# A change to a kernel

A Trainium2 kernel in raw Bass. Each change is traced through the code before it is run; then its result is given, and at the end why.

## The inputs

From the reference program:

~~~python
D_MODEL = 1024
BATCH = 1
SEQ = 512
DEPTH = 2
DEC_BATCH = 8
DEC_SEQ = 1
PAST_LEN = 4096
PAGE_SIZE = 128
MIX_WIDTH = D_MODEL
A_WIDTH = MIX_WIDTH // 2
B_WIDTH = MIX_WIDTH - A_WIDTH
HEAD_DIM = 128
A_HEADS = A_WIDTH // HEAD_DIM
B_HEADS = B_WIDTH // HEAD_DIM
CONV_W = 4
CHUNK = 64
ROPE_BASE = 10000.0
EPS = 1e-6
L2_EPS = 1e-6
FF_RAW = -(-8 * D_MODEL // 3)
D_FF = -(-FF_RAW // 256) * 256
IN_SIZES = (3 * A_WIDTH, A_WIDTH, A_HEADS, A_HEADS, B_WIDTH, B_WIDTH, B_WIDTH, B_WIDTH)
IN_WIDTH = sum(IN_SIZES)
kernel_name = "hybrid_gdn_retention_decoder_step"
_drawn_inputs = setup_inputs
def setup_inputs(seed: int = 0) -> dict:
    key = jax.random.key(seed)
    ks = jax.random.split(key, 20)
    f32 = jnp.float32
    nrm = lambda k, s, sc: jax.random.normal(k, s, f32) * sc
    return {
        "x_prompt": nrm(ks[0], (BATCH, SEQ, D_MODEL), 1.0),
        "x_sample": nrm(ks[1], (DEC_BATCH, DEC_SEQ, D_MODEL), 1.0),
        "state_conv": nrm(ks[2], (DEPTH, DEC_BATCH, CONV_W - 1, 3 * A_WIDTH), 1.0),
        "state_gdn": nrm(ks[3], (DEPTH, DEC_BATCH, A_HEADS, HEAD_DIM, HEAD_DIM), 0.5),
        "state_ret": nrm(ks[4], (DEPTH, DEC_BATCH, B_HEADS, HEAD_DIM, HEAD_DIM), 1.0),
        "w_in": nrm(ks[5], (DEPTH, D_MODEL, IN_WIDTH), D_MODEL ** -0.5),
        "conv_w": nrm(ks[6], (DEPTH, CONV_W, 3 * A_WIDTH), CONV_W ** -0.5),
        "a_log": jnp.log(jax.random.uniform(ks[7], (DEPTH, A_HEADS), f32, 1.0, 16.0)),
        "dt_bias": nrm(ks[8], (DEPTH, A_HEADS), 0.1),
        "gdn_norm_w": 1.0 + nrm(ks[9], (DEPTH, HEAD_DIM), 0.02),
        "ret_norm_w": 1.0 + nrm(ks[10], (DEPTH, HEAD_DIM), 0.02),
        "w_out": nrm(ks[11], (DEPTH, MIX_WIDTH, D_MODEL), MIX_WIDTH ** -0.5),
        "norm_mix_pre": 1.0 + nrm(ks[12], (DEPTH, D_MODEL), 0.02),
        "norm_mix_post": 1.0 + nrm(ks[13], (DEPTH, D_MODEL), 0.02),
        "norm_ffn_pre": 1.0 + nrm(ks[14], (DEPTH, D_MODEL), 0.02),
        "norm_ffn_post": 1.0 + nrm(ks[15], (DEPTH, D_MODEL), 0.02),
        "w_gate_up": nrm(ks[16], (DEPTH, D_MODEL, 2 * D_FF), D_MODEL ** -0.5),
        "w_down": nrm(ks[17], (DEPTH, D_FF, D_MODEL), D_FF ** -0.5),
    }
def setup_inputs(seed=0):
    import zlib
    import numpy as np
    out = dict(_drawn_inputs(seed))
    spreads = {}
    factors = {}
    for name, (base, spread) in spreads.items():
        noise = np.random.default_rng([zlib.crc32(name.encode()), seed]).standard_normal(out[name].shape)
        drawn = base * np.exp(spread * noise) if base else spread * noise
        out[name] = __import__('jax').numpy.asarray(drawn.astype(out[name].dtype))
    for name, factor in factors.items():
        out[name] = (out[name] * factor).astype(out[name].dtype)
    return out
~~~

## The kernel

This version passes the check below. Parts that the changes do not touch are left out, as marked.

~~~python
import math
import concourse.bass as bass
import numpy as np
from concourse import mybir
from contextlib import ExitStack
def trunk(nc, xT, w_slabs, w_ba, w_rows, dt_bias, a_log, conv_hist, state_gdn, state_ret, c_f32, c_rope,
          c_mask, yT, conv_tail, gdn_prompt, ret_prompt, gdn_sample, ret_sample, a_tmp, x_tmp):
    fp32 = mybir.dt.float32
    fp32r = mybir.dt.float32r
    bf16 = mybir.dt.bfloat16
    ALU = mybir.AluOpType
    ACT = mybir.ActivationFunctionType
    P = 128
    KT = 8
    H = 4
# ... lines 16 to 18 left out
    FT = 22
    DEPTH = w_slabs.shape[0]
    SLABS = w_slabs.shape[1]
    D = KT * P
# ... lines 23 to 26 left out
    HC = HALF + NBH
# ... lines 28 to 30 left out
    EPS = 1e-6
# ... lines 32 to 34 left out
    NS, NW = 2, 3
    S_OR, S_OG, S_GU, S_DN = 32, 36, 40, 84
    T_OR, T_OG, T_GU, T_DN, TILES = 32, 40, 48, 92, 100
    assert SLABS == S_DN + KT * FT // 8
    C_ID, C_ONE, C_LE, C_GT = 0, P, 2 * P, 3 * P
# ... lines 40 to 47 left out
    R_MPRE, R_MPOST, R_FPRE, R_FPOST = 0, KT, 2 * KT, 3 * KT
    R_CONV = 4 * KT
    R_GN = R_CONV + CW * QKV
    R_RN = R_GN + 1
    NR = R_RN + 1
# ... lines 53 to 57 left out
    with ctx:
# ... lines 59 to 62 left out
        hT = sb("hT", [P, KT, 2, HC])
# ... lines 64 to 66 left out
        Wh = sb("Wh", [P, NW, KT, P], fp32r)
        Wl = sb("Wl", [P, NW, KT, P], fp32r)
        Xh = sb("Xh", [P, KT, 2, HC], fp32r)
        wba = sb("wba", [P, DEPTH, KT, 2 * H])
        wb2 = sb("wb2", [P, KT, 4 * H], fp32r)
        prm = sb("prm", [P, DEPTH, NR])
        histT = sb("histT", [P, DEPTH, QKV, NB, CW - 1])
        rb = sb("rb", [P, 2, HC])
        sqb = sb("sqb", [P, 2, 2 * HC])
# ... lines 76 to 111 left out
        HF = 2 * HC
# ... lines 113 to 120 left out
        Xl = at("Xl", XL0, 0, [P, KT, 2, HC], fp32r)
        fT = at("fT", XL0, 0, [P, KT, 2, HC])
        rope = at("rope", RP0, 0, [P, 2, 2, HC])
        dst = at("dst", RP0, 0, [P, 2, 4, P])
        upd = at("upd", UP0, 0, [P, 2, HC])
        ss = at("ss", UP0, 0, [P, 2, HC])
# ... lines 127 to 167 left out
        S = at("S", A0, o, [P, H, P])
# ... lines 169 to 172 left out
        actH = at("actH", A0, 0, [P, FT, 2, HC], fp32r)
        actL = at("actL", A0, FT * HF, [P, FT, 2, HC], fp32r)
# ... lines 175 to 180 left out
        PS = ctx.enter_context(nc.psum_tensor("PS", [P, 8, 512], fp32))
        def bank4(i):
            return PS[:, i, :].rearrange("p (h n) -> p h n", h=H)
        def pj(slot):
            return PS[:, 2 * slot:2 * slot + 2, 0:HC]
        B_BA, B_G, B_ST, B_SD, B_DR, B_DG, B_QK, B_DN = 0, 64, 96, 128, 192, 224, 288, 352
        ident = cf[:, C_ID:C_ID + P]
        ones = cf[:, C_ONE:C_ONE + P]
# ... lines 189 to 191 left out
        sqh = sqb[:].rearrange("p s (a n) -> p s a n", a=2)
# ... lines 193 to 196 left out
        def mT(k):
            return mT0[:, k] if k < H else mT1[:, k - H]
# ... lines 199 to 204 left out
        def flat2(ap):
            return ap.rearrange("p a b -> p (a b)")
# ... lines 207 to 209 left out
            return i // 2, slice((i % 2) * P, (i % 2 + 1) * P)
        names = (
# ... lines 212 to 225 stand in the diff
            "dve_step act_step pool_step").split()
        s = {n: sem(n) for n in names}
        class Steps:
# ... lines 229 to 234 left out
                self.n += 1
                ins.then_inc(self.own, 1)
# ... lines 237 to 242 stand in the diff
                last = 8 * (n - S_DN) + 7
                if (last + 1) % FT:
                    eng.wait_ge(s["slab_part"], l * 20 + (n - S_DN - (n - S_DN > 10)) + 1)
                    return
                t = T_DN + last // FT
            elif n >= S_GU:
                t = n - S_GU + T_GU
            elif n >= S_OR:
                t = T_OR + 2 * (n - S_OR) + 1
            else:
# ... lines 253 to 258 stand in the diff
                l, n = divmod(G, SLABS)
                if G >= NS:
                    sp.wait_ge(s["lo_split"], G - NS + 1)
                sp.dma_start(stage[:, G % NS], w_slabs[l, n].rearrange("p (k n) -> p k n", k=KT)).then_inc(s[f"slab{G % NS}_loaded"], 16)
            def x_part(i):
                sp.dma_start(hT[:, 2 * i:2 * i + 2], xT[:, 2 * i:2 * i + 2]).then_inc(s[f"x{i}_loaded"], 16)
            x_part(0)
            sp.dma_start(prm[:], w_rows).then_inc(s["row_loaded"], 16)
            slab(0)
            sp.dma_start(cf[:], c_f32).then_inc(s["const_loaded"], 16)
# ... lines 269 to 279 left out
            for l in range(DEPTH):
                for n in range(SLABS):
# ... lines 282 to 293 left out
                    if n == 28:
                        sp.wait_ge(s["xq_stored"], (l + 1) * 32)
                        sp.wait_ge(s["x_zeroed"], (l + 1) * 2)
                        for i, x in enumerate((Xinv, XT)):
                            for d in range(NBK):
                                r = slice(d * BL, (d + 1) * BL)
                                sp.dma_start(x[r, :, :, r].rearrange("p c h j -> p (c h) j"), x_tmp[l, i, :, d].rearrange("c r j -> r c j")).then_inc(s["x_loaded"], 16)
                    if n == 42:
                        sp.wait_ge(s["silu_done"], (l + 1) * QKV)
                        sp.dma_start(conv_tail[l], tailT[:]).then_inc(s["tail_stored"], 16)
                    if n == 44:
                        sp.wait_ge(s["s_ready"], (l + 1) * NC)
                        sp.dma_start(gdn_prompt[l], S[:]).then_inc(s["state_stored"], 16)
                        sp.wait_ge(s["srf_ready"], l + 1)
# ... lines 308 to 321 stand in the diff
                w = (u // 2 + H) % (2 * H) if reading else u // 2
                src = (state_gdn if w < H else state_ret)[l, w % H, :, 4 * (u % 2):4 * (u % 2) + 4, :]
                n = l * 16 + (u // 2) + (0 if reading else 8)
                pool.dma_start(dst[:, u % 2], src).then_inc(s[f"dst{u % 2}_loaded"], 16)
            def store_state(l, u):
                w = u // 2
                pool.wait_ge(s["dst_new"], l * 16 + u + 1)
                to = (gdn_sample if w < H else ret_sample)[l, w % H, :, 4 * (u % 2):4 * (u % 2) + 4, :]
                pool.dma_start(to, dst[:, u % 2]).then_inc(s[f"dst{u % 2}_stored"], 16)
# ... lines 331 to 389 left out
        def _(pe):
            mm, tr = nc.tensor.matmul, nc.tensor.transpose
            pe.wait_ge(s["const_loaded"], 32)
            def mm6(slot, ws, pos, xh, xl, first, last):
                for w, x in ((Wh, xh), (Wh, xl), (Wl, xh)):
# ... lines 395 to 428 stand in the diff
                        t, j = divmod(at_step[0], KT)
                        at_step[0] += 1
# ... lines 431 to 434 left out
                        if j == KT - 1:
                            ins.then_inc(s["tile_done"], 1)
                def out_tiles(i0, i1, s0, t0, k0):
                    for i in range(i0, i1):
                        if i % 2 == 0:
                            wait_slab(l, s0 + i // 2)
                        wait_tile(l, t0 + i)
                        for j in range(H):
                            ins = mm6(i % 2, (l * SLABS + s0 + i // 2) % NW, (i % 2) * H + j, Xh[:, k0 + j], Xl[:, k0 + j], j == 0, j == H - 1)
                        ins.then_inc(s["tile_done"], 1)
                def ret_a(c):
# ... lines 446 to 452 stand in the diff
                    cs = slice(c * P, (c + 1) * P)
                    for h in range(H):
# ... lines 455 to 459 left out
                    ins.then_inc(s["rtr_mm"], 1)
                def ret_b(c):
                    cs = slice(c * P, (c + 1) * P)
                    pe.wait_ge(s["rk_ready"], l * NC + c + 1)
# ... lines 464 to 578 left out
                def products(c):
# ... lines 580 to 587 left out
                        pe.wait_ge(s["decode_read"], l + 1)
                    cs = slice(c * P, (c + 1) * P)
# ... lines 590 to 596 stand in the diff
                        mm(PS[0:4 * H, 6 + a, 0:HC], wb2[:, j, :], Xh[:, j, a, :], start=j == 0, stop=False)
                        ins = mm(PS[0:2 * H, 6 + a, 0:HC], wb2[:, j, 0:2 * H], Xl[:, j, a, :], start=False, stop=j == KT - 1)
                ins.then_inc(s["ba_done"], 1)
                proj(3 * KT)
                pe.wait_ge(s["badiag_ready"], l + 1)
                for c in range(NC):
                    mm(PS[:, 7, B_BA + c * 2 * H:B_BA + (c + 1) * 2 * H], ba16[:, c // 2, (c % 2) * P:(c % 2 + 1) * P], cf[0:4 * H, C_E8:C_E8 + 2 * H], start=True, stop=True)
                mm(PS[:, 6, 0:NB * 2 * H], cf[0:4 * H, C_ONE:C_ONE + P], bad[:].rearrange("a b n -> a (b n)"), start=True, stop=True).then_inc(s["bad_done"], 1)
# ... lines 605 to 727 left out
                out_tiles(5, 7, S_OR, T_OR, H)
                pe.wait_ge(s["cat_done"], l * NC + NC - 1)
                out_rows(NC - 1)
# ... lines 731 to 746 stand in the diff
                        ins = tr(PS[0:3 * H * NB, 6, (2 * i + group) * P:(2 * i + group + 1) * P], flat2(kv[:, group]).bitcast(fp32), ident)
                ins.then_inc(s["row_T"], 1)
                for i in range(2, 2 * FT):
                    wait_slab(l, S_GU + i)
                    wait_tile(l, T_GU + i)
                    for j in range(KT):
                        ins = mm6(i % 2, (l * SLABS + S_GU + i) % NW, j, Xh[:, j], Xl[:, j], j == 0, j == KT - 1)
# ... lines 754 to 760 stand in the diff
                        if b % 8 == 0:
                            wait_slab(l, S_DN + b // 8)
                        if i == 0:
                            pe.wait_ge(s["act_ready"], l * FT + j + 1)
                        ins = mm6(i % 2, (l * SLABS + S_DN + b // 8) % NW, b % 8, actH[:, j], actL[:, j], j == 0, j == FT - 1)
                        if j == FT - 1:
# ... lines 767 to 773 stand in the diff
            step = Steps(act, s["act_step"])
            def exp_tables():
                nc.scalar.preload_act_table_set("natural_log_exp_and_others")
            def silu_tables():
                nc.scalar.preload_act_table_set("silu_and_others")
            def hi(G):
                if G < DEPTH * SLABS:
                    act.wait_ge(s[f"slab{G % NS}_loaded"], (G // NS + 1) * 16)
                    if G >= NW:
                        wait_free(act, G - NW)
# ... lines 784 to 827 stand in the diff
                def ret_rows(c):
                    act.wait_ge(s["rod_mm"], l * NC + c + 1)
                    A(oR[:, c], bank4(5), ACT.Copy).then_inc(s["oR_ready"], 1)
                    act.wait_ge(s["oR_ready"], l * NC + c + 1)
                    for h in range(H):
                        ins = A(dump[:, h, :], oR[:, c, h, :], ACT.Square, accum_out=nrR[:, 0, c * H + h:c * H + h + 1])
                    ins.then_inc(s["oRsq_ready"], 1)
                def first_tap(j):
                    u, row = j % 2, R_CONV + conv_row(j)
                    act.wait_ge(s["raw_ready"], l * QKV + j + 1)
                    if j >= 2:
                        act.wait_ge(s["silu_done"], l * QKV + j - 1)
                    A(conv[:, u], raw[:, u, 0:CONV_N], ACT.Copy, scale=prm[:, l, row:row + 1]).then_inc(s["tap_ready"], 1)
                def silu_tile(j):
# ... lines 842 to 845 left out
                    to = (kT, vT, qT)[j // H][:, j % H, :]
# ... lines 847 to 967 left out
                dec_h = Xh[:, 0:H].rearrange("p k a n -> p (k a) n")[:, :, HALF:HC]
                A(dec_h, gatesZ[:].rearrange("p h a n -> p (h a) n")[:, :, HALF:HC], ACT.Copy).then_inc(s["dcath_ready"], 1)
# ... lines 970 to 986 stand in the diff
                    act.wait_ge(s["tile_free0"], (T0 + T_GU + 2 * j) // 2 + 1)
                    A(gp[:], gp[:], ACT.Silu).then_inc(s["gate_silu"], 1)
                    hi(G0 + S_GU + 2 * j + 1 + NW)
# ... lines 990 to 1002 stand in the diff
            step = Steps(dve, s["dve_step"])
            def sig(ins, name, count):
                ins.then_inc(s[name], 1)
                dve.wait_ge(s[name], count)
            def lo(G):
                if G < DEPTH * SLABS:
                    dve.wait_ge(s["hi_split"], G + 1)
                    V.tensor_tensor(Wl[:, G % NW], stage[:, G % NS], Wh[:, G % NW].bitcast(fp32), ALU.subtract).then_inc(s["lo_split"], 1)
            for l in range(DEPTH):
                G0, T0 = l * SLABS, l * TILES
                def done(t):
                    dve.wait_ge(s["tile_done"], T0 + t + 1)
                def freed(ins, t):
# ... lines 1016 to 1034 stand in the diff
                    dve.wait_ge(s["ba_loaded"], 16)
                    dve.wait_ge(s["const_loaded"], 32)
# ... lines 1037 to 1043 stand in the diff
                    if r:
                        sig(ins, "rope_scaled", l + 1)
# ... lines 1046 to 1068 left out
                def conv_tile(t, between=None):
                    j, u = (t - 12 if t < 16 else t - 16), t % 2
                    row = R_CONV + conv_row(j)
# ... lines 1072 to 1079 left out
                    sig(V.tensor_copy(win[:, :, 0:CW - 1], histT[:, l, j]), "raw_ready", l * QKV + j + 1)
# ... lines 1081 to 1190 left out
                        V.scalar_tensor_tensor(gs[:], ga[:, :, H:2 * H], -1.0, ga[:, :, H:2 * H], ALU.mult, ALU.max).then_inc(s["gate_pre"], 1)
# ... lines 1192 to 1340 left out
                lo(G0 + S_OR + NW + 2)
                gate_cat(NC - 1)
                out_half(6)
                rest_cat(NC - 1)
# ... lines 1345 to 1363 stand in the diff
                    cols = C_E3 + (u // 2 % H) * NB + (u % 2) * 4
                    n = 3 * H * NB
                    V.tensor_tensor(vblks[u % 2], vrows[:, u // 8, :].unsqueeze(1).to_broadcast([n, 4, P]), cf[0:n, cols:cols + 4].unsqueeze(2).to_broadcast([n, 4, P]), ALU.mult).then_inc(s["vblk_ready"], 1)
                def new_state(u):
# ... lines 1368 to 1370 left out
                    to = dst[:, half]
                    if w < H:
                        for i in range(4):
                            b = 4 * half + i
                            ins = V.scalar_tensor_tensor(to[:, i, :], to[:, i, :], adec[:, b, w:w + 1], PS[:, 4 + half, i * P:(i + 1) * P], ALU.mult, ALU.add)
# ... lines 1376 to 1382 stand in the diff
                    dve.wait_ge(s["act_a"], l * FT + j)
                    freed(V.tensor_tensor(gp[:], pj(0), rb[:], ALU.mult), t)
                    lo(G0 + S_GU + 2 * j + NW)
# ... lines 1386 to 1392 left out
                    dve.wait_ge(s["act_ready"], l * FT + j)
                    freed(V.tensor_tensor(up[:], pj(1), rb[:], ALU.mult), t + 1)
                    evacuated(t + 1)
                    dve.wait_ge(s["gate_silu"], l * FT + j + 1)
# ... lines 1397 to 1400 left out
                    if 1 <= j < 16:
                        value_block(j)
# ... lines 1403 to 1422 stand in the diff
    gamma = 1.0 - 2.0 ** (-5.0 - np.arange(heads))
# ... lines 1424 to 1434 left out
    pos = np.concatenate([tok[:seq // 2], new, tok[seq // 2:], new])
# ... lines 1436 to 1448 left out
    H, out = heads, []
# ... lines 1450 to 1455 left out
        for k0 in (H, 0):
# ... lines 1457 to 1466 left out
def kernel(**inputs):
# ... lines 1468 to 1472 left out
    def add(name, a):
        arrays[name] = np.ascontiguousarray(a)
        args.append(nc.dram_tensor(name, a.shape, mybir.dt.from_np(a.dtype), kind="ExternalInput").ap())
    ins = {n: np.asarray(a) for n, a in inputs.items()}
# ... lines 1477 to 1479 left out
    P, H, kt, half = dim, heads, d // dim, seq // 2
# ... lines 1481 to 1506 left out
        args.append(nc.dram_tensor(name, shape, mybir.dt.float32, kind="Internal").ap())
# ... lines 1508 to 1522 left out
~~~

## The check

Each version is built for the chip and then run in the instruction-level simulator with its race detector on. The run must end, and the outputs must be finite and agree with the reference within bounds. A version can fail by a data race, a semaphore race, a deadlock, NaN or inf, wrong values, a read of memory that it has not written, or a refusal by the build. The simulator fills memory that was never written with NaN and refuses most reads of bytes that still belong to an earlier tile.

## Change 1, to the kernel above

~~~diff
--- before.py
+++ after.py
@@ -212,14 +212,14 @@
             "const_loaded row_loaded ba_loaded hist_loaded adt_loaded rope_loaded rope_reloaded x0_loaded x1_loaded x2_loaded "
             "x3_loaded slab0_loaded slab1_loaded dst0_loaded dst1_loaded dst0_stored dst1_stored tail_stored "
             "state_stored y_stored a_stored a_loaded xq_stored x_loaded "
-            "tile_done slab_part x_sums norm_sum ba_done bad_done gst_done rtr_mm rod_mm v_T k_T st_mm sd_mm "
+            "tile_done half_done slab_part x_sums norm_sum ba_done bad_done gst_done rtr_mm rod_mm v_T k_T st_mm sd_mm "
             "dr_mm dec_mm aT_T kq_mm tO_T y_mm x_mm w_mm vn_mm qs_mm ds_mm o_mm oT_T dsum_mm row_T outer_mm kk_mm "
-            "tile_free0 tile_free1 lo_split h_ready x_ready sq_added wba_ready raw_ready rope_scaled badiag_ready gate_pre "
+            "tile_free0 tile_free1 half_free lo_split h_ready x_ready sq_added wba_ready raw_ready rope_scaled badiag_ready gate_pre "
             "g_ready conv_done rv_ready rs_ready bv_ready dkin_ready prod_ready mt_ready a_ready xq_ready pt_ready onR_ready "
             "catR_done catDR_ready catD_ready dsq_ready dcat_ready decode_read y_ready x_new s_ready o_ready osum_ready "
             "on_ready cat_done catX_ready catRX_ready m_ready rows_ready vblk_ready dst_new act_a act_ready c1_ready "
             "k3_ready nrR_pre srf_ready gate_up "
-            "hi_split sq_ready rb_ready xh_ready gate_exp eg_ready rk_ready oR_ready oRsq_ready gB_ready silu_done sqk_ready tap_ready kst_ready "
+            "hi_split sq_ready xsq_ready rb_ready xh_ready gate_exp eg_ready rk_ready oR_ready oRsq_ready gB_ready silu_done sqk_ready tap_ready kst_ready "
             "kt_ready stat_exp dk_ready nrR_ready gZ_ready wT_ready vn_ready osq_ready orms_ready cath_ready "
             "catRh_ready drms_ready dcath_ready gate_silu ah_ready f_ready "
             "x_zeroed mtk_ready kc_ready kd_ready s_decayed "
@@ -237,6 +237,21 @@
             def need(self):
                 if self.n:
                     self.eng.wait_ge(self.own, self.n)
+        HN = 2 * KT
+        SPLIT = KT - 2 + 1
+        def nth(l, n, k, a):
+            if n == 3 or n == 0 and l == 0 or n == 1 and k < 2:
+                return 2 * k + a + 1
+            if n == 1:
+                return 4 + a * (KT - 2) + k - 1
+            return a * KT + k + 1
+        def nth_added(n, k, a):
+            if n == 1 and k >= 2:
+                return 4 + a * (KT - 3) + k - 1
+            return 2 * k + a + 1
+        def nth_norm(l, n):
+            return (l * 2 + n // 2) * HN
+        ADDED = HN - 2
         def wait_free(eng, G):
             l, n = divmod(G, SLABS)
             if n >= S_DN:
@@ -253,6 +268,7 @@
                 t = n
             eng.wait_ge(s["tile_done"], l * TILES + t + 1)
         block = ctx.enter_context(nc.Block())
+        Y_PARTS = [(0, 0, 4), (0, 4, 8), (1, 0, 3), (1, 3, 6), (1, 6, 8)]
         @block.sync
         def _(sp):
             def slab(G):
@@ -308,14 +324,14 @@
                         sp.dma_start(ret_prompt[l], Sr[:]).then_inc(s["state_stored"], 16)
                     if l * SLABS + n >= 2:
                         slab(l * SLABS + n)
-            for k in range(KT):
-                sp.wait_ge(s["h_ready"], (DEPTH - 1) * 2 * KT + KT + k + 1)
-                sp.dma_start(yT[:, k], hT[:, k]).then_inc(s["y_stored"], 16)
+            for a, k0, k1 in Y_PARTS:
+                sp.wait_ge(s["h_ready"], nth_norm(DEPTH - 1, 3) + a * KT + k1)
+                sp.dma_start(yT[:, k0:k1, a], hT[:, k0:k1, a]).then_inc(s["y_stored"], 16)
             sp.wait_ge(s["tail_stored"], DEPTH * 16)
             sp.wait_ge(s["state_stored"], DEPTH * 32)
             for a in range(2):
                 sp.wait_ge(s[f"dst{a}_stored"], 16 * DEPTH * 8)
-            sp.wait_ge(s["y_stored"], 16 * KT)
+            sp.wait_ge(s["y_stored"], 16 * len(Y_PARTS))
         @block.gpsimd
         def _(pool):
             def load_state(l, u, reading):
@@ -395,34 +411,58 @@
                     for a in range(2):
                         ins = mm(PS[:, 2 * slot + a, 0:HC], w[:, ws, pos, :], x[:, a, :], start=first and w is Wh and x is xh, stop=last and w is Wl)
                 return ins
+            def mm3(slot, a, ws, pos, xh, xl, first, last):
+                for w, x in ((Wh, xh), (Wh, xl), (Wl, xh)):
+                    ins = mm(PS[:, 2 * slot + a, 0:HC], w[:, ws, pos, :], x[:, a, :], start=first and w is Wh and x is xh, stop=last and w is Wl)
+                return ins
             def wait_tile(l, t):
                 T_ = l * TILES + t
                 if T_ >= 2:
                     pe.wait_ge(s[f"tile_free{t % 2}"], T_ // 2)
             def wait_slab(l, n):
                 pe.wait_ge(s["lo_split"], l * SLABS + n + 1)
-            def add_sums(l, n, k):
-                pe.wait_ge(s["sq_ready"], (l * 4 + n) * KT + k + 1)
-                for a in range(2):
-                    ins = mm(PS[:, 4 + a, 0:HC], ones, sqh[:, k % 2, a, :], start=k == 0, stop=k == KT - 1)
-                ins.then_inc(s["x_sums"], 1)
-            def norm_sum(l, n):
-                pe.wait_ge(s["sq_added"], (l * 2 + n // 2 + 1) * KT)
-                for a in range(2):
-                    ins = mm(PS[:, 4 + a, 0:HC], ones, ss[:, a, :], start=True, stop=True)
-                ins.then_inc(s["norm_sum"], 1)
+            def add_sums(l, n, k, a):
+                pe.wait_ge(s["xsq_ready"], nth_norm(l, n) + nth(l, n, k, a))
+                mm(PS[:, 4 + a, 0:HC], ones, sqh[:, k % 2, a, :], start=k == 0, stop=k == KT - 1).then_inc(s["x_sums"], 1)
+            def norm_sum(l, n, a):
+                pe.wait_ge(s["sq_added"], (l * 2 + n // 2) * ADDED + nth_added(n, KT - 2, a))
+                mm(PS[:, 4 + a, 0:HC], ones, ss[:, a, :], start=True, stop=False)
+                pe.wait_ge(s["sq_ready"], nth_norm(l, n) + nth(l, n, KT - 1, a))
+                mm(PS[:, 4 + a, 0:HC], ones, sqh[:, 1, a, :], start=False, stop=True).then_inc(s["norm_sum"], 1)
             for l in range(DEPTH):
-                def first_two(n, n0, t0):
+                def first_two():
                     for u in range(2):
-                        wait_slab(l, n0 + u)
-                        wait_tile(l, t0 + u)
+                        wait_slab(l, u)
                     for k in range(KT):
-                        pe.wait_ge(s["x_ready"], l * 2 * KT + (KT if n else 0) + k + 1)
+                        pe.wait_ge(s["x_ready"], 2 * k + 2)
                         for u in range(2):
-                            ins = mm6(u, (l * SLABS + n0 + u) % NW, k, Xh[:, k], Xl[:, k], k == 0, k == KT - 1)
+                            ins = mm6(u, u, k, Xh[:, k], Xl[:, k], k == 0, k == KT - 1)
                             if k == KT - 1:
                                 ins.then_inc(s["tile_done"], 1)
-                        add_sums(l, n, k)
+                        for a in range(2):
+                            add_sums(l, 0, k, a)
+                def first_halves(n, n0, t0):
+                    for a in range(2):
+                        for k in range(KT):
+                            pe.wait_ge(s["x_ready"], nth_norm(l, n) + nth(l, n, k, a))
+                            if k:
+                                add_sums(l, n, k, a)
+                            for u in range(2):
+                                if k == 0 and a == 0:
+                                    wait_slab(l, n0 + u)
+                                    if n == 0 and u == 0:
+                                        wait_tile(l, t0)
+                                    else:
+                                        pe.wait_ge(s["half_free"], l * SPLIT + (SPLIT - 2 + u if n else 0))
+                                if k == 0 and a == 1:
+                                    wait_tile(l, t0 + u)
+                                ins = mm3(u, a, (l * SLABS + n0 + u) % NW, k, Xh[:, k], Xl[:, k], k == 0, k == KT - 1)
+                                if k == KT - 1 and a == 1:
+                                    ins.then_inc(s["tile_done"], 1)
+                            if k == 0:
+                                add_sums(l, n, k, a)
+                            if a == 0 and k == 3:
+                                norm_sum(l if n else l - 1, 1 if n else 3, 1)
                 at_step = [2 * KT]
                 def proj(steps):
                     for _ in range(steps):
@@ -446,7 +486,7 @@
                     if c == 0:
                         for a in range(2):
                             pe.wait_ge(s[f"tile_free{a}"], l * TILES // 2 + 6)
-                        pe.wait_ge(s["rb_ready"], l * 4 + 1)
+                        pe.wait_ge(s["rb_ready"], (l * 4 + 1) * 2)
                     else:
                         pe.wait_ge(s["rs_ready"], l * NC + c)
                         pe.wait_ge(s["oR_ready"], l * NC + c)
@@ -590,7 +630,10 @@
                     for h in range(H):
                         ins = mm(PS[:, 4 + c, h * P:(h + 1) * P], kT[:, h, cs], qT[:, h, cs], start=True, stop=True)
                     ins.then_inc(s["kq_mm"], 1)
-                first_two(0, 0, 0)
+                if l == 0:
+                    first_two()
+                else:
+                    first_halves(0, 0, 0)
                 pe.wait_ge(s["wba_ready"], l + 1)
                 for a in range(2):
                     for j in range(KT):
@@ -731,16 +774,28 @@
                 out_tiles(7, 8, S_OR, T_OR, H)
                 pe.wait_ge(s["catX_ready"], (l + 1) * NC)
                 pe.wait_ge(s["dcat_ready"], l + 1)
-                out_tiles(0, KT, S_OG, T_OG, 0)
-                norm_sum(l, 1)
+                out_tiles(0, 2, S_OG, T_OG, 0)
+                for a in range(2):
+                    for i in range(2, KT):
+                        if a == 0 and i % 2 == 0:
+                            wait_slab(l, S_OG + i // 2)
+                        if a == 0 and i >= 4:
+                            pe.wait_ge(s["half_free"], l * SPLIT + i - 3)
+                        else:
+                            wait_tile(l, T_OG + i)
+                        for j in range(H):
+                            ins = mm3(i % 2, a, (l * SLABS + S_OG + i // 2) % NW, (i % 2) * H + j, Xh[:, j], Xl[:, j], j == 0, j == H - 1)
+                        ins.then_inc(s["tile_done" if a else "half_done"], 1)
+                        if a and i == 3:
+                            norm_sum(l, 1, 0)
                 def outer(u):
                     pe.wait_ge(s["vblk_ready"], l * 16 + u + 1)
                     if u >= 2:
                         pe.wait_ge(s["dst_new"], l * 16 + u - 1)
                     elif u == 0:
-                        pe.wait_ge(s["rb_ready"], l * 4 + 3)
+                        pe.wait_ge(s["rb_ready"], (l * 4 + 3) * 2)
                     mm(PS[:, 4 + u % 2, :], krows[:, u // 8, :], vblks[u % 2].rearrange("p a n -> p (a n)"), start=True, stop=True).then_inc(s["outer_mm"], 1)
-                first_two(2, S_GU, T_GU)
+                first_halves(2, S_GU, T_GU)
                 pe.wait_ge(s["k3_ready"], l + 1)
                 for i, kv in enumerate((k3, v3)):
                     for group in range(2):
@@ -754,7 +809,7 @@
                     ins.then_inc(s["tile_done"], 1)
                     if i >= 4 and i % 2 == 0 and i < 36:
                         outer((i - 4) // 2)
-                for i in range(KT):
+                for i in range(KT - 1):
                     wait_tile(l, T_DN + i)
                     for j in range(FT):
                         b = i * FT + j
@@ -767,7 +822,24 @@
                             ins.then_inc(s["tile_done"], 1)
                         elif b % 8 == 7:
                             ins.then_inc(s["slab_part"], 1)
-                norm_sum(l, 3)
+                i = KT - 1
+                wait_tile(l, T_DN + i)
+                for a in range(2):
+                    for j in range(FT):
+                        b = i * FT + j
+                        if a == 0 and b % 8 == 0:
+                            wait_slab(l, S_DN + b // 8)
+                        ins = mm3(i % 2, a, (l * SLABS + S_DN + b // 8) % NW, b % 8, actH[:, j], actL[:, j], j == 0, j == FT - 1)
+                        if a == 0 and j == FT - 1:
+                            ins.then_inc(s["half_done"], 1)
+                        elif a and j == FT - 1:
+                            ins.then_inc(s["tile_done"], 1)
+                        elif a and b % 8 == 7:
+                            ins.then_inc(s["slab_part"], 1)
+                        if a and j == 7:
+                            norm_sum(l, 3, 0)
+                if l + 1 == DEPTH:
+                    norm_sum(l, 3, 1)
         @block.scalar
         def _(act):
             A = nc.scalar.activation
@@ -784,44 +856,54 @@
                     A(Wh[:, G % NW], stage[:, G % NS], ACT.Copy).then_inc(s["hi_split"], 1)
             for l in range(DEPTH):
                 G0, T0 = l * SLABS, l * TILES
-                def square(n, k, src):
+                def square(n, k, src, a=None, l=l):
+                    h = 0 if a is None else a
                     if n % 2 == 0:
                         if k >= 2:
-                            act.wait_ge(s["x_sums"], l * 2 * KT + (n // 2) * KT + k - 1)
-                        else:
-                            act.wait_ge(s["sq_added"], l * 2 * KT + (n // 2) * KT)
+                            act.wait_ge(s["x_sums"], nth_norm(l, n) + nth(l, n, k - 2, 1 if a is None else a))
+                        elif l or n:
+                            m, o = (l, 1) if n else (l - 1, 3)
+                            if k == 0:
+                                act.wait_ge(s["sq_added"], (m * 2 + o // 2) * ADDED + nth_added(o, KT - 2, h))
+                            else:
+                                act.wait_ge(s["norm_sum"], (m * 2 + o // 2) * 2 + h + 1)
                     else:
                         if k >= 2:
-                            act.wait_ge(s["sq_added"], (l * 2 + n // 2) * KT + k - 1)
+                            act.wait_ge(s["sq_added"], (l * 2 + n // 2) * ADDED + nth_added(n, k - 2, 1 if a is None else a))
                         elif n == 1:
                             act.wait_ge(s["st_mm"], (l + 1) * 2 * H)
                         else:
-                            act.wait_ge(s["x_sums"], (l + 1) * 2 * KT)
-                    A(sqh[:, k % 2], src, ACT.Square).then_inc(s["sq_ready"], 1)
-                def root_mean(n):
+                            act.wait_ge(s["x_sums"], nth_norm(l, n) + HN)
+                    to = sqh[:, k % 2] if a is None else sqh[:, k % 2, a]
+                    A(to, src, ACT.Square).then_inc(s["sq_ready" if n % 2 else "xsq_ready"], 2 if a is None else 1)
+                def root_mean(n, a, l=l):
+                    T0 = l * TILES
                     if n % 2 == 0:
-                        act.wait_ge(s["x_sums"], l * 2 * KT + (n // 2) * KT + KT)
-                    else:
-                        act.wait_ge(s["norm_sum"], l * 2 + n // 2 + 1)
-                        for a in range(2):
-                            act.wait_ge(s[f"tile_free{a}"], (T0 + (32 if n == 1 else T_DN)) // 2)
-                    step(A(rb[:], PS[:, 4:6, 0:HC], ACT.Ln, scale=1.0 / D, bias=EPS))
-                    A(rb[:], rb[:], ACT.Exp, scale=-0.5).then_inc(s["rb_ready"], 1)
-                exp_tables()
-                for k in range(KT):
-                    if l == 0:
-                        if k == 0:
-                            act.wait_ge(s["row_loaded"], 16)
+                        act.wait_ge(s["x_sums"], nth_norm(l, n) + nth(l, n, KT - 1, a))
+                    else:
+                        act.wait_ge(s["norm_sum"], (l * 2 + n // 2) * 2 + a + 1)
+                        for u in range(2):
+                            act.wait_ge(s[f"tile_free{u}"], (T0 + (32 if n == 1 else T_DN)) // 2)
+                    step(A(rb[:, a], PS[:, 4 + a, 0:HC], ACT.Ln, scale=1.0 / D, bias=EPS))
+                    A(rb[:, a], rb[:, a], ACT.Exp, scale=-0.5).then_inc(s["rb_ready"], 1)
+                def round_x(n, k, a, l=l):
+                    act.wait_ge(s["h_ready"], nth_norm(l, n) - HN + a * KT + k + 1)
+                    if n == 0 and k == 0 and a == 0:
+                        act.wait_ge(s["tile_done"], (l - 1) * TILES + T_DN)
+                    row = (R_FPRE if n else R_MPRE) + k
+                    A(Xh[:, k, a], hT[:, k, a], ACT.Copy, scale=prm[:, l, row:row + 1]).then_inc(s["xh_ready"], 1)
+                    square(n, k, hT[:, k, a], a, l)
+                if l == 0:
+                    exp_tables()
+                    act.wait_ge(s["row_loaded"], 16)
+                    for k in range(KT):
                         act.wait_ge(s[f"x{k // 2}_loaded"], 16)
-                    else:
-                        act.wait_ge(s["h_ready"], l * 2 * KT - KT + k + 1)
-                    if l and k == 0:
-                        act.wait_ge(s["tile_done"], T0 - TILES + T_DN)
-                    A(Xh[:, k], hT[:, k], ACT.Copy, scale=prm[:, l, R_MPRE + k:R_MPRE + k + 1]).then_inc(s["xh_ready"], 1)
-                    square(0, k, hT[:, k])
-                    if l == 0 and k < 3:
-                        hi(k)
-                root_mean(0)
+                        A(Xh[:, k], hT[:, k], ACT.Copy, scale=prm[:, l, R_MPRE + k:R_MPRE + k + 1]).then_inc(s["xh_ready"], 2)
+                        square(0, k, hT[:, k])
+                        if k < 3:
+                            hi(k)
+                    root_mean(0, 0)
+                    root_mean(0, 1)
                 def ret_copy(c):
                     act.wait_ge(s["rtr_mm"], l * NC + c + 1)
                     A(T[:, 0], bank4(4), ACT.Copy).then_inc(s["rk_ready"], 1)
@@ -970,17 +1052,40 @@
                 hi(G0 + S_OR + NW + 2)
                 round_cat(NC - 1)
                 hi(G0 + S_OR + NW + 3)
+                for k in range(2):
+                    if k:
+                        hi(G0 + S_OG + NW)
+                    act.wait_ge(s[f"tile_free{k}"], (T0 + T_OG + k) // 2 + 1)
+                    square(1, k, mT(k))
+                for k in range(2, KT):
+                    act.wait_ge(s["half_free"], l * SPLIT + k - 1)
+                    square(1, k, mT(k)[:, 0], 0)
+                def square_out(k):
+                    act.wait_ge(s[f"tile_free{k % 2}"], (T0 + T_OG + k) // 2 + 1)
+                    square(1, k, mT(k)[:, 1], 1)
+                square_out(2)
+                square_out(3)
+                root_mean(1, 0)
+                hi(G0 + S_OG + NW + 1)
+                square_out(4)
+                round_x(2, 0, 0)
+                square_out(5)
+                hi(G0 + S_OG + NW + 2)
+                round_x(2, 1, 0)
+                square_out(6)
+                round_x(2, 2, 0)
+                square_out(7)
+                hi(G0 + S_OG + NW + 3)
+                for k in range(3, 5):
+                    round_x(2, k, 0)
+                root_mean(1, 1)
+                for k in range(5, KT):
+                    round_x(2, k, 0)
                 for k in range(KT):
-                    if k % 2:
-                        hi(G0 + S_OG + NW + k // 2)
-                    act.wait_ge(s[f"tile_free{k % 2}"], (T0 + T_OG + k) // 2 + 1)
-                    square(1, k, mT(k))
-                root_mean(1)
-                for k in range(KT):
-                    act.wait_ge(s["h_ready"], l * 2 * KT + k + 1)
-                    A(Xh[:, k], hT[:, k], ACT.Copy, scale=prm[:, l, R_FPRE + k:R_FPRE + k + 1]).then_inc(s["xh_ready"], 1)
-                    square(2, k, hT[:, k])
-                root_mean(2)
+                    round_x(2, k, 1)
+                    if k == 3:
+                        root_mean(2, 0)
+                root_mean(2, 1)
                 silu_tables()
                 for j in range(FT):
                     hi(G0 + S_GU + 2 * j + NW)
@@ -990,13 +1095,43 @@
                     act.wait_ge(s["act_a"], l * FT + j + 1)
                     A(actH[:, j], up[:], ACT.Copy).then_inc(s["ah_ready"], 1)
                 exp_tables()
-                for i in range(KT * FT // 8):
+                def square_down(k):
+                    act.wait_ge(s[f"tile_free{k % 2}"], (T0 + T_DN + k) // 2 + 1)
+                    if k < KT - 1:
+                        square(3, k, fT[:, k])
+                    else:
+                        square(3, k, fT[:, k, 1], 1)
+                for i in range(KT * FT // 8 - NW):
                     hi(G0 + S_DN + i + NW)
+                    for k in range(KT - 2):
+                        if (FT * k + FT - 1) // 8 == i:
+                            square_down(k)
+                square_down(KT - 2)
+                act.wait_ge(s["half_free"], (l + 1) * SPLIT)
+                square(3, KT - 1, fT[:, KT - 1, 0], 0)
+                if l + 1 < DEPTH:
+                    hi(G0 + SLABS)
+                    root_mean(3, 0)
+                    round_x(0, 0, 0, l + 1)
+                    hi(G0 + SLABS + 1)
+                    round_x(0, 1, 0, l + 1)
+                    round_x(0, 2, 0, l + 1)
+                    square_down(KT - 1)
+                    hi(G0 + SLABS + 2)
+                    for k in range(3, 5):
+                        round_x(0, k, 0, l + 1)
+                    root_mean(3, 1)
+                    for k in range(5, KT):
+                        round_x(0, k, 0, l + 1)
                     for k in range(KT):
-                        if (FT * k + FT - 1) // 8 == i:
-                            act.wait_ge(s[f"tile_free{k % 2}"], (T0 + T_DN + k) // 2 + 1)
-                            square(3, k, fT[:, k])
-                root_mean(3)
+                        round_x(0, k, 1, l + 1)
+                        if k == 3:
+                            root_mean(0, 0, l + 1)
+                    root_mean(0, 1, l + 1)
+                else:
+                    root_mean(3, 0)
+                    square_down(KT - 1)
+                    root_mean(3, 1)
         @block.vector
         def _(dve):
             V = nc.vector
@@ -1016,19 +1151,29 @@
                     ins.then_inc(s[f"tile_free{t % 2}"], 1)
                 def evacuated(t):
                     dve.wait_ge(s[f"tile_free{t % 2}"], (T0 + t) // 2 + 1)
-                def rest_x(n, k, row, layer=l):
-                    count = layer * 2 * KT + (KT if n else 0) + k + 1
-                    dve.wait_ge(s["xh_ready"], count)
-                    V.scalar_tensor_tensor(Xl[:, k], hT[:, k], prm[:, layer, row + k:row + k + 1], Xh[:, k].bitcast(fp32), ALU.mult, ALU.subtract).then_inc(s["x_ready"], 1)
-                def add_squares(n, k):
-                    dve.wait_ge(s["sq_ready"], (l * 4 + n) * KT + k + 1)
-                    sig(V.tensor_tensor(flat2(ss[:]), flat2(ss[:]), sqb[:, k % 2], ALU.add), "sq_added", (l * 2 + n // 2) * KT + k + 1)
-                def new_h(n, k, src, row):
-                    step(V.scalar_tensor_tensor(upd[:], src, prm[:, l, row + k:row + k + 1], rb[:], ALU.mult, ALU.mult))
-                    sig(V.tensor_tensor(hT[:, k], hT[:, k], upd[:], ALU.add), "h_ready", l * 2 * KT + (n // 2) * KT + k + 1)
+                def rest_x(n, k, a, layer=l):
+                    row = (R_FPRE if n else R_MPRE) + k
+                    dve.wait_ge(s["xh_ready"], nth_norm(layer, n) + nth(layer, n, k, a))
+                    V.scalar_tensor_tensor(Xl[:, k, a], hT[:, k, a], prm[:, layer, row:row + 1], Xh[:, k, a].bitcast(fp32), ALU.mult, ALU.subtract).then_inc(s["x_ready"], 1)
+                def add_squares(n, k, a=None):
+                    b = 1 if a is None else a
+                    dve.wait_ge(s["sq_ready"], nth_norm(l, n) + nth(l, n, k, b))
+                    if a is None:
+                        ins = V.tensor_tensor(flat2(ss[:]), flat2(ss[:]), sqb[:, k % 2], ALU.add)
+                    else:
+                        ins = V.tensor_tensor(ss[:, a], ss[:, a], sqh[:, k % 2, a], ALU.add)
+                    ins.then_inc(s["sq_added"], 2 if a is None else 1)
+                    dve.wait_ge(s["sq_added"], (l * 2 + n // 2) * ADDED + nth_added(n, k, b))
+                def new_h(n, k, a, src):
+                    row = (R_FPOST if n == 3 else R_MPOST) + k
+                    if k == 0:
+                        dve.wait_ge(s["rb_ready"], (l * 4 + n) * 2 + a + 1)
+                    step(V.scalar_tensor_tensor(upd[:, a], src, prm[:, l, row:row + 1], rb[:, a], ALU.mult, ALU.mult))
+                    sig(V.tensor_tensor(hT[:, k, a], hT[:, k, a], upd[:, a], ALU.add), "h_ready", nth_norm(l, n) + a * KT + k + 1)
                 if l == 0:
                     for k in range(KT):
-                        rest_x(0, k, R_MPRE)
+                        dve.wait_ge(s["xh_ready"], 2 * k + 2)
+                        V.scalar_tensor_tensor(Xl[:, k], hT[:, k], prm[:, l, R_MPRE + k:R_MPRE + k + 1], Xh[:, k].bitcast(fp32), ALU.mult, ALU.subtract).then_inc(s["x_ready"], 2)
                         if k < 3:
                             lo(k)
                 if l == 0:
@@ -1037,7 +1182,7 @@
                     dve.wait_ge(s["hist_loaded"], 16)
                 step(V.tensor_copy(wb2[:, :, 0:2 * H], wba[:, l]))
                 V.tensor_tensor(wb2[:, :, 2 * H:4 * H], wba[:, l], wb2[:, :, 0:2 * H].bitcast(fp32), ALU.subtract).then_inc(s["wba_ready"], 1)
-                dve.wait_ge(s["rb_ready"], l * 4 + 1)
+                dve.wait_ge(s["rb_ready"], (l * 4 + 1) * 2)
                 dve.wait_ge(s["rope_reloaded" if l else "rope_loaded"], 16)
                 for r in range(2):
                     ins = V.tensor_tensor(rope[:, r], rope[:, r], rb[:], ALU.mult)
@@ -1345,19 +1490,41 @@
                 out_half(7)
                 lo(G0 + S_OR + NW + 3)
                 step(V.memset(ss[:], 0.0))
-                for k in range(KT):
+                for k in range(2):
                     done(T_OG + k)
                     evacuated(T_OR + k)
-                    freed(V.tensor_tensor(mT(k), mT(k), pj(k % 2), ALU.add), T_OG + k)
-                    if k % 2:
-                        lo(G0 + S_OG + NW + k // 2)
+                    freed(V.tensor_tensor(mT(k), mT(k), pj(k), ALU.add), T_OG + k)
+                    if k:
+                        lo(G0 + S_OG + NW)
                     add_squares(1, k)
-                dve.wait_ge(s["rb_ready"], l * 4 + 2)
+                for k in range(2, KT):
+                    dve.wait_ge(s["half_done"], l * SPLIT + k - 1)
+                    evacuated(T_OR + k)
+                    V.tensor_tensor(mT(k)[:, 0], mT(k)[:, 0], PS[:, 2 * (k % 2), 0:HC], ALU.add).then_inc(s["half_free"], 1)
+                    if k < KT - 1:
+                        add_squares(1, k, 0)
+                def second_half(k):
+                    done(T_OG + k)
+                    freed(V.tensor_tensor(mT(k)[:, 1], mT(k)[:, 1], PS[:, 2 * (k % 2) + 1, 0:HC], ALU.add), T_OG + k)
+                    if k < KT - 1:
+                        add_squares(1, k, 1)
+                second_half(2)
+                second_half(3)
+                lo(G0 + S_OG + NW + 1)
                 for k in range(KT):
-                    new_h(1, k, mT(k), R_MPOST)
+                    new_h(1, k, 0, mT(k)[:, 0])
                     if k:
-                        rest_x(2, k - 1, R_FPRE)
-                rest_x(2, KT - 1, R_FPRE)
+                        rest_x(2, k - 1, 0)
+                    if k < 4:
+                        second_half(k + 4)
+                        if k % 2:
+                            lo(G0 + S_OG + NW + 2 + k // 2)
+                rest_x(2, KT - 1, 0)
+                for k in range(KT):
+                    new_h(1, k, 1, mT(k)[:, 1])
+                    if k:
+                        rest_x(2, k - 1, 1)
+                rest_x(2, KT - 1, 1)
                 def value_block(u):
                     if u >= 2:
                         dve.wait_ge(s["outer_mm"], l * 16 + u - 1)
@@ -1376,7 +1543,7 @@
                     else:
                         ins = V.scalar_tensor_tensor(to.rearrange("p b e -> p (b e)"), to.rearrange("p b e -> p (b e)"), cf[:, C_GS + w - H:C_GS + w - H + 1], PS[:, 4 + half, :], ALU.mult, ALU.add)
                     ins.then_inc(s["dst_new"], 1)
-                dve.wait_ge(s["rb_ready"], l * 4 + 3)
+                dve.wait_ge(s["rb_ready"], (l * 4 + 3) * 2)
                 for j in range(FT):
                     t = T_GU + 2 * j
                     done(t)
@@ -1403,20 +1570,40 @@
                     dve.wait_ge(s["ah_ready"], l * FT + j + 1)
                     V.tensor_tensor(actL[:, j], up[:], actH[:, j].bitcast(fp32), ALU.subtract).then_inc(s["act_ready"], 1)
                 step(V.memset(ss[:], 0.0))
-                for i in range(KT * FT // 8):
+                def down_tile(k):
+                    done(T_DN + k)
+                    freed(V.tensor_copy(fT[:, k], pj(k % 2)), T_DN + k)
+                    add_squares(3, k)
+                for i in range(KT * FT // 8 - NW):
                     lo(G0 + S_DN + i + NW)
-                    for k in range(KT):
+                    for k in range(KT - 2):
                         if (FT * k + FT - 1) // 8 == i:
-                            done(T_DN + k)
-                            freed(V.tensor_copy(fT[:, k], pj(k % 2)), T_DN + k)
-                            add_squares(3, k)
-                dve.wait_ge(s["rb_ready"], l * 4 + 4)
+                            down_tile(k)
+                down_tile(KT - 2)
+                dve.wait_ge(s["half_done"], (l + 1) * SPLIT)
+                V.tensor_copy(fT[:, KT - 1, 0], PS[:, 2, 0:HC]).then_inc(s["half_free"], 1)
+                dve.wait_ge(s["half_free"], (l + 1) * SPLIT)
+                lo(G0 + SLABS)
                 for k in range(KT):
-                    new_h(3, k, fT[:, k], R_FPOST)
+                    new_h(3, k, 0, fT[:, k, 0])
                     if k and l + 1 < DEPTH:
-                        rest_x(0, k - 1, R_MPRE, l + 1)
+                        rest_x(0, k - 1, 0, l + 1)
+                    if k == 1:
+                        lo(G0 + SLABS + 1)
+                    if k == 3:
+                        done(T_DN + KT - 1)
+                        freed(V.tensor_copy(fT[:, KT - 1, 1], PS[:, 3, 0:HC]), T_DN + KT - 1)
+                    if k == 4:
+                        lo(G0 + SLABS + 2)
                 if l + 1 < DEPTH:
-                    rest_x(0, KT - 1, R_MPRE, l + 1)
+                    rest_x(0, KT - 1, 0, l + 1)
+                evacuated(T_DN + KT - 1)
+                for k in range(KT):
+                    new_h(3, k, 1, fT[:, k, 1])
+                    if k and l + 1 < DEPTH:
+                        rest_x(0, k - 1, 1, l + 1)
+                if l + 1 < DEPTH:
+                    rest_x(0, KT - 1, 1, l + 1)
 def _constants(nc_, heads, seq, nb, past_len=4096, rope_base=10000.0):
     P = 128
     i = np.arange(P)
~~~

### Trace

1. Hunks in order.
- Names: `half_done`, `half_free`, `xsq_ready` are added.
- Count helpers `nth`, `nth_added`, `nth_norm`; constants HN=16, SPLIT=7, ADDED=14.
- `Y_PARTS`: five y stores on `y_stored`.
- PE: `mm3`; per-half `add_sums` and `norm_sum` (banks 4, 5); `first_two` for layer 0 and `first_halves` otherwise (banks 0 to 3).
- `ret_a` and `outer` thresholds on `rb_ready` are doubled.
- PE: OG tiles 2..7 and down tile 7 are run by halves.
- ACT: `square`, `root_mean`, `round_x` by halves; the tail works on layer l+1.
- DVE: `rest_x`, `add_squares`, `new_h` by halves; mT, fT, hT, ss, upd, Xl.

2. Counts. For n=1, `nth` gives 1..4 for k<2, then 5..10 for a=0 and 11..16 for a=1. ACT issues full squares 0 and 1 (2 each), a=0 for k=2..7, then `square_out(2..7)`: the same order. `nth_added` for n=1 gives 5..9 and 10..14; DVE adds k=2..6 per half, so 14. For n=3, seven full adds give 14. `xsq_ready` runs a*8+k+1, matching `round_x` order; layer 0 increments by 2, reaching 16. `norm_sum` order on PE is (1,0), (1,1), (3,0), (3,1), four a layer, which matches `(l*2+n//2)*2+a+1`. `rb_ready` rises 8 a layer: 2 after n=0, 3 and 4 for n=1, 6 after n=2, 7 and 8 for n=3. All printed waits agree.

3. Increments of 2 on `xh_ready`, `x_ready`, `sq_added` and the squares. The Trainium skill's overview says that compute semaphores increment by 1. Is 2 refused? The printed code shows no earlier compute increment above 1, and no printed builder rule rejects one. This remains a residual risk. Logically, a wait for 1 or 3 is met by the value 2 or 4, from one engine's ordered stream.

4. Do aliases hurt? `upd` and `ss` both sit at UP0, offset 0, same shape. `new_h(1,k,0)` writes `upd[:,0]` while `add_squares(1,k,1)` and PE's `norm_sum(l,1,1)` use `ss[:,1]`: disjoint halves. `upd[:,0]` is written only after `rb_ready` for a=0, hence after PE read `ss[:,0]`. The a=1 writes wait for `rb_ready` +2, after the other read. `Xl` and `fT` also coincide. `rest_x(0,k-1,0)` follows `new_h(3,k,0)`, and the ACT squares of that half precede rb. `fT[:,7,1]` is written at k==3, while `rest_x(...,0)` touches half 0 only.

5. sqh slots. `square(2,0,..,0)` reuses slot 0 half 0 after `sq_added` 9 (k=6, a=0). `square(2,1,..,0)` reuses slot 1 after `norm_sum` l*4+1, which is PE's read of square 7. Half 1 waits for 14 and l*4+2. For layer l+1, m=l and o=3 give 13+h and (l*2+1)*2+h+1. The k>=2 squares wait for the sum of k-2 in the same half. Each write follows its slot's last read.

6. OG phase on PE. Tiles 0 and 1 are whole. a=0: i=2 and 3 use `wait_tile`; i=4 waits `half_free` 1 (k=2 left bank 0), i=7 waits 4 (k=5 left bank 2). a=1: i=4 waits for tile 42 freed by `second_half(2)`. `norm_sum(l,1,0)` after i=3 needs `sq_added` 9 and `sq_ready` 10, both reached from `half_done` alone. No circle. Slabs 37, 38, 39 stay resident for both halves: `wait_free` of 37 is tile 43, counted only in a=1.

7. DVE/ACT interleave there. DVE `lo(40)` needs ACT's `hi(40)`, after `square_out(2)`, `square_out(3)` and `root_mean(1,0)`. DVE `second_half(4)` needs `square_out(4)`, which ACT reaches with no DVE wait beyond counts given. `round_x(2,2,0)` waits x_sums 1: PE finishes i=7 (tile 45 freed at k=1), then `first_halves` k=0 needs x_ready 1, `lo(40)`, `lo(41)` (DVE k=1), `half_free` 5 and 6. All exist already. `second_half(7)`, then `square_out(7)`, `hi(42)`, `lo(42)`. `root_mean(1,1)` needs PE at k=3, hence x_ready 4 from `rest_x(2,3,0)` at DVE k=4, whose `round_x` is already issued. The chain advances.

8. Xh overwrites. `round_x(2,k,0)` writes half 0 after h_ready, after rb for a=0, after PE's a=0 phase. PE's a=1 phase reads `x[:, 1, :]`. `round_x(2,k,1)` depends on `norm_sum(l,1,1)`, issued after every OG matmul. PE matmuls complete in program order by the Trainium skill on TensorE, so the reads are over.

9. Down tail. Last tile: b=154..175, slabs 19, 20, 21, three slots. `slab_part` for b=159 and 167 rises in a=1, giving 19 and 20. `hi(G0+SLABS)` waits for 19, reached at a=1, j=5, with nothing pending before it. `norm_sum(l,3,0)` at j=7 needs sq_ready 15, given before that hi. `hi(+1)` waits for 20, `hi(+2)` for tile 99. The shortened loops end at i=18, slab 105; slabs 106..108 follow, as before.

10. Layer 1 start. PE u=0 waits tile_free0>=50 (tile 98). u=1 waits half_free>=7 (bank 2) and `lo(+1)` at DVE k==1. `round_x(0,2,0)` waits x_sums 1, available then. `square_down(7)` waits tile_free1 50, done by DVE at k==3 after `rest_x(0,2,0)`, whose xh increment precedes the square. `root_mean(3,1)` needs PE k=3, x_ready 4, from DVE k=4; `round_x(0,3,0)` comes after `hi(+2)`, needing tile 99. For a=1, `wait_tile` protects banks 1 and 3. No circle. In the last layer, PE issues `norm_sum(l,3,1)` after tile 99, and ACT squares half 1 between its roots. It ends.

11. Banks 4 and 5. `add_sums` a=0 starts bank 4 after x_ready, hence after ACT read it; while bank 4's group is open, `norm_sum` uses bank 5, so by the PSUM page no zero region clears the other. `add_sums` a=1 starts bank 5 after rb a=1. `norm_sum`'s second matmul has start=False in the same columns and accumulates.

12. rb. `root_mean(2,0)` follows `round_x(2,3,1)`, so all a=0 `new_h` reads are over. `root_mean(3,*)` waits for all gate/up tiles freed. `root_mean(0,a,l+1)` waits for that half's eight sums.

13. DVE read after write: `mT(7)[:,0]` is covered by rb, which hangs on the square after `half_free`; `fT[:,7,0]` by its own wait; `fT[:,7,1]` by `evacuated`. The activation table: `exp_tables()` before the down loop still covers Ln and Exp of layer 1's first norm. The y parts need h_ready 4, 8, 11, 14, 16 past the base; the final wait is 80.

14. Left-out pool and sync lines may wait on the rescaled semaphores; they are not printed and not judged.

15. Weighing: no printed line fails. The riskiest new access is `upd[:,0]` over `ss` while half 1 is still summed, closed by `upd[:, a]` together with the rb wait per half. What remains is the increment of 2 and unseen counts. The forecast is a pass.

Verdict before the run: it passes the check (chance of passing: 83 in 100).

### Result

The version passed the check. It also gave the right result on a Trainium2 chip.

## Why change 1 passed

A near version failed with a data race:

~~~text
RaceCondition: Single-core race (core 0)
WRITE(sqb) without proper synchronization with prior op READ(sqb) which is DVE instruction #417, but this WRITE is only synchronized with DVE instructions through #416.
Prior Instruction I-16106 : DVE TensorTensor wait:S[sq_ready]>=30 out=[dt.float32@ss_54_set+260:[[520, 128], [1, 260]]] in=[dt.float32@ss_54_set+260:[[520, 128], [1, 260]], dt.float32@sqb_set+780:[[1040, 128], [1, 260]]] op=AluOpType.add  update:S[sq_added]++1
[cut]
~~~

From that version to this one:

~~~diff
--- before.py
+++ after.py
@@ -220,5 +220,5 @@
             "on_ready cat_done catX_ready catRX_ready m_ready rows_ready vblk_ready dst_new act_a act_ready c1_ready "
             "k3_ready nrR_pre srf_ready gate_up "
-            "hi_split sq_ready rb_ready xh_ready gate_exp eg_ready rk_ready oR_ready oRsq_ready gB_ready silu_done sqk_ready tap_ready kst_ready "
+            "hi_split sq_ready xsq_ready rb_ready xh_ready gate_exp eg_ready rk_ready oR_ready oRsq_ready gB_ready silu_done sqk_ready tap_ready kst_ready "
             "kt_ready stat_exp dk_ready nrR_ready gZ_ready wT_ready vn_ready osq_ready orms_ready cath_ready "
             "catRh_ready drms_ready dcath_ready gate_silu ah_ready f_ready "
@@ -423,10 +423,10 @@
                 pe.wait_ge(s["lo_split"], l * SLABS + n + 1)
             def add_sums(l, n, k, a):
-                pe.wait_ge(s["sq_ready"], (l * 4 + n) * HN + nth(l, n, k, a))
+                pe.wait_ge(s["xsq_ready"], nth_norm(l, n) + nth(l, n, k, a))
                 mm(PS[:, 4 + a, 0:HC], ones, sqh[:, k % 2, a, :], start=k == 0, stop=k == KT - 1).then_inc(s["x_sums"], 1)
             def norm_sum(l, n, a):
                 pe.wait_ge(s["sq_added"], (l * 2 + n // 2) * ADDED + nth_added(n, KT - 2, a))
                 mm(PS[:, 4 + a, 0:HC], ones, ss[:, a, :], start=True, stop=False)
-                pe.wait_ge(s["sq_ready"], (l * 4 + n) * HN + nth(l, n, KT - 1, a))
+                pe.wait_ge(s["sq_ready"], nth_norm(l, n) + nth(l, n, KT - 1, a))
                 mm(PS[:, 4 + a, 0:HC], ones, sqh[:, 1, a, :], start=False, stop=True).then_inc(s["norm_sum"], 1)
             for l in range(DEPTH):
@@ -876,5 +876,5 @@
                             act.wait_ge(s["x_sums"], nth_norm(l, n) + HN)
                     to = sqh[:, k % 2] if a is None else sqh[:, k % 2, a]
-                    A(to, src, ACT.Square).then_inc(s["sq_ready"], 2 if a is None else 1)
+                    A(to, src, ACT.Square).then_inc(s["sq_ready" if n % 2 else "xsq_ready"], 2 if a is None else 1)
                 def root_mean(n, a, l=l):
                     T0 = l * TILES
@@ -1158,5 +1158,5 @@
                 def add_squares(n, k, a=None):
                     b = 1 if a is None else a
-                    dve.wait_ge(s["sq_ready"], (l * 4 + n) * HN + nth(l, n, k, b))
+                    dve.wait_ge(s["sq_ready"], nth_norm(l, n) + nth(l, n, k, b))
                     if a is None:
                         ins = V.tensor_tensor(flat2(ss[:]), flat2(ss[:]), sqb[:, k % 2], ALU.add)
~~~

Most fragile is the half-split tail, where ACT issues squares of two norms interleaved: `square_out(4)`, `round_x(2, 0, 0)`, `square_out(5)`. The line that keeps it right is `then_inc(s["sq_ready" if n % 2 else "xsq_ready"], ...)`: each semaphore then counts squares in the order in which `nth` numbers them.

The near version put all of them on `sq_ready`. Its message shows DVE waiting for 30, adding into `ss` half 1 from `sqb` offset 780, which is slot 1, half 1. In layer 0 that fits `add_squares(1, 5, 1)`: 16 + `nth` 14 = 30. Recounting ACT: 16 for norm 0, 4 for the two full squares, 6 for half 0, squares 2 and 3 of half 1 make 28, `square_out(4)` 29, and the square in `round_x(2, 0, 0)` 30. Square 5 would be number 31. DVE could read the slot before square 5 wrote it; that later ACT write is likely the unsynchronised WRITE, since the cut message does not name it.

Here the same add waits for 14 on `sq_ready`: 4 + 6 + squares 2, 3, 4 and 5. The deciding rule, that a wait must not be met by increments issued before its producer, comes from the code's counts and the message. This version also gave the right result on the chip.

The trace in hindsight. Step 2 decided it, by matching the `sq_ready` and `xsq_ready` counts to issue order, and step 5 added slot reuse. The outcome rests on a sound cause, but no step says that norm 2 squares fall between `square_out` calls, and step 15 ranks `upd` over `ss` as the riskiest place instead. Step 1 is false in "`first_two` for layer 0 and `first_halves` otherwise": `first_halves(2, S_GU, T_GU)` also runs in layer 0. The other recounted numbers hold: 43 for slab 37, 50 for tile 98, 19 and 20 for `slab_part`, 80 for `y_stored`. The result settles step 3's doubt: increments of 2 were accepted in the simulator and on the chip. Step 14 rested on left-out lines, and the pass shows no fault there.

To carry over. When a change interleaves two phases on one engine, recount every semaphore that both phases increment, in actual issue order; a wait numbered by phase can be met by the other phase's increment unless each phase has its own semaphore.
